# A change to a kernel

A Trainium2 kernel in raw Bass. Each change is traced through the code before it is run; then its result is given, and at the end why.

## The inputs

From the reference program:

~~~python
D_MODEL = 1024
BATCH = 1
SEQ = 1024
DEPTH = 2
BRANCH_WIDTH = 512
N_BRANCHES = 3
NORM_EPS = 1e-6
RWKV_HEADS = 8
RWKV_HEAD_DIM = 64
RWKV_WIDTH = RWKV_HEADS * RWKV_HEAD_DIM
RWKV_DECAY_LORA = 64
RWKV_AAA_LORA = 64
RWKV_VRES_LORA = 32
RWKV_GN_EPS = 64e-5
RWKV_SHIFT_SIZES = (RWKV_WIDTH, RWKV_WIDTH, RWKV_WIDTH, RWKV_DECAY_LORA, RWKV_AAA_LORA)
RWKV_SHIFT_COLS = 3 * RWKV_WIDTH + RWKV_DECAY_LORA + RWKV_AAA_LORA
GMLP_WIDTH = 512
GMLP_GROUPS = 8
GMLP_GROUP_DIM = GMLP_WIDTH // GMLP_GROUPS
GMLP_CHUNK = 128
GMLP_LN_EPS = 1e-5
MLA_HEADS = 8
MLA_Q_LORA = 384
MLA_KV_LORA = 256
MLA_NOPE = 64
MLA_ROPE = 32
MLA_V = 64
MLA_WIDTH = MLA_HEADS * MLA_V
ROPE_THETA = 10000.0
ATTN_BLOCK = 128
IN_SEG_SIZES = (RWKV_SHIFT_COLS, RWKV_WIDTH,
                GMLP_WIDTH, GMLP_WIDTH, GMLP_WIDTH,
                MLA_Q_LORA, MLA_KV_LORA, MLA_ROPE, MLA_WIDTH,
                N_BRANCHES * D_MODEL)
IN_COLS = sum(IN_SEG_SIZES)
~~~

The reference program's inputs, by name, type and shape:

~~~text
x: float32 [1, 1024, 1024]
positions: int32 [1, 1024]
w_in: float32 [2, 1024, 7968]
pre_norm: float32 [2, 1024]
post_norm: float32 [2, 1024]
rwkv_mu: float32 [2, 1664]
rwkv_w0: float32 [2, 512]
rwkv_w_up: float32 [2, 64, 512]
rwkv_a0: float32 [2, 512]
rwkv_a_up: float32 [2, 64, 512]
rwkv_k_k: float32 [2, 512]
rwkv_k_a: float32 [2, 512]
rwkv_r_k: float32 [2, 8, 64]
rwkv_ln_w: float32 [2, 512]
rwkv_ln_b: float32 [2, 512]
rwkv_v0: float32 [1, 512]
rwkv_v_down: float32 [1, 1024, 32]
rwkv_v_up: float32 [1, 32, 512]
gmlp_ln_w: float32 [2, 512]
gmlp_ln_b: float32 [2, 512]
gmlp_w_s: float32 [2, 8, 128, 128]
gmlp_b_s: float32 [2, 8, 128]
mla_q_norm: float32 [2, 384]
mla_w_uq: float32 [2, 384, 768]
mla_kv_norm: float32 [2, 256]
mla_w_ukv: float32 [2, 256, 1024]
w_branch: float32 [2, 3, 512, 1024]
w_out: float32 [2, 1024, 1024]
~~~

## The kernel

This version passes the check below. Parts that the changes do not touch are left out, as marked.

~~~python
import math
from contextlib import ExitStack
import numpy as np
import concourse.bass as bass
from concourse import mybir
F32 = mybir.dt.float32
F32R = mybir.dt.float32r
I32 = mybir.dt.int32
ACT = mybir.ActivationFunctionType
ALU = mybir.AluOpType
AX = mybir.AxisListType
P = 128
# ... lines 13 to 360 left out
                    nc.vector.tensor_scalar(fk[:, u, :], a[:, u, :], 1.0, pcol("k_a", i * 2 + u), ALU.subtract, ALU.mult).then_inc(s["f_done"], 1)
                for u in both:
                    dve.wait_ge(s["f_done"], i * 2 + u + 1)
                    dve.wait_ge(s["kk_raw"], i * 2 + u + 1)
                    k = row(mix, i * 2 + (u + 4))
                    nc.vector.scalar_tensor_tensor(k, fk[:, u, :], 1.0, k, ALU.add, ALU.mult).then_inc(s["k_done"], 1)
                for u in both:
                    dve.wait_ge(s["kk_raw"], i * 2 + u + 1)
                    dve.wait_ge(s["rn_done"], i * 2 + u + 1)
                    nc.vector.tensor_tensor(kk[:, u, :], kk[:, u, :], rn[:, u, :], ALU.mult).then_inc(s["kk_done"], 1)
                for u in both:
                    dve.wait_ge(s["vgated"], i * 2 + u + 1)
                    nc.vector.scalar_tensor_tensor(row(v, i * 2 + u), vg[:, u, :], g.pcol("flag", 0), row(mix, i * 2 + (u + 8)), ALU.mult, ALU.add)\
                        .then_inc(s["v_done"], 1)
                for u in both:
                    dve.wait_ge(s["k_done"], i * 2 + u + 1)
                    dve.wait_ge(s["v_done"], i * 2 + u + 1)
                    nc.vector.scalar_tensor_tensor(rk[:, u, :], row(mix, i * 2 + u), pcol("r_k", i * 2 + u), row(mix, i * 2 + (u + 4)),
                                                   ALU.mult, ALU.mult).then_inc(s["rk_done"], 1)
                for u in both:
                    dve.wait_ge(s["e_done"], i * 2 + u + 1)
                    nc.vector.memset(sg[:, u, :, 0:1], 0.0).then_inc(s["zeroed"], 1)
                    arj = ar[:, bass.ds(i * 2 + u, 1)].rearrange("p o c x t -> p (o c) x t")
                    nc.vector.scalar_tensor_tensor(arj[:, :, 0, :], ep[:, u, :, 0:CH], -1.0, chunks(kk[:, u, :]), ALU.mult, ALU.mult)
                    nc.vector.tensor_tensor(arj[:, :, 1, :], ep[:, u, :, 1:CH + 1], chunks(row(mix, i * 2 + u)), ALU.mult).then_inc(s["ar_done"], 1)
                for u in both:
                    dve.wait_ge(s["b_done"], i * 2 + u + 1)
                    dve.wait_ge(s["ar_done"], i * 2 + u + 1)
                    dve.wait_ge(s["rk_done"], i * 2 + u + 1)
                    nc.vector.tensor_tensor(chunks(row(mix, i * 2 + u)), em[:, u, :, 1:CH + 1], chunks(a[:, u, :]), ALU.mult)
                    nc.vector.tensor_tensor(row(decay, i * 2 + u)[:, 0:NC - 1], ep[:, u, 0:NC - 1, CH], em[:, u, 1:NC, 0], ALU.mult)
                    dve.wait_ge(s["rk_sum"], i * 2 + u + 1)
                    nc.vector.tensor_tensor(row(mix, i * 2 + (u + 8)), two(ps, 4 if u else 6), row(v, i * 2 + u), ALU.mult)\
                        .then_inc(s["step_done" if u else "first_done"], 1)
def rwkv_chunk_phase(nc, g, l, mix, ar, decay, v):
    with ExitStack() as ctx:
        def sb(name, *shape):
            return ctx.enter_context(nc.sbuf_tensor(name, [P, *shape], F32))
        bp, kp = sb("b_padded", NP, 2, CH), sb("k_padded", NP, 2, CH)
        a_in, v_in, bk_in = sb("a_in", NP, CH), sb("v_in", NP, CH), sb("bk_in", 2, NP, CH)
        am = g.y[:, 0:NP, :].rearrange("p j t -> p (j t)").rearrange("p (h x t) -> p h x t", h=NH, x=4)
        ab, xi = (mix[:, n, :].rearrange("p (h t) -> p h t", h=NH) for n in (12, 13))
        gi = sb("inverse", NH, CH)
        zm = sb("z_masked", NH, CH // 2)
        bkt, vt = sb("bk_tokens", 2, NH, HD), sb("v_tokens", NH, HD)
        bt, kt = bkt[:, 0], bkt[:, 1]
        ws, us = sb("w_in_sbuf", NH, HD), sb("u_in_sbuf", NH, HD)
        st, st2, sbd = sb("state", NP, HD), sb("state_sum", NP, HD), sb("state_diag", NP, 2, HD)
        ps = g.ps
        names = ("staged", "a_staged", "t_made", "t_ready", "a_made", "a_masked", "ab_made", "ab_ready", "g_ready", "x_made",
                 "x_ready", "z_made", "z_masked", "dg_made", "w_made", "w_ready", "u_made", "u_ready", "s_made", "state_ready",
                 "y_made", "y_ready", "unit_done", "s_added", "s_scaled")
        s = dict(zip(names, g.loop_sems(*["rc_" + n for n in names])))
        zeroed, padded, copied = g.sems("rc_zeroed rc_padded rc_v_copied")
        g.start()
        block = ctx.enter_context(nc.Block())
        bf, kf = mix[:, 0:NP, :], mix[:, NP:2 * NP, :]
        yf = bf
        def tokens(c):
            return bass.ds(c * CH, CH)
        def n_rows(lev):
            return CH if lev < 6 else HD
        def odd(ap, n):
            return ap.rearrange("p h (b two n) -> p h b two n", two=2, n=n)[:, :, :, 1, :]
        A_BANKS = (2, 6, 7)
        @block.sync
        def _(sp):
            sp.wait_ge(g.v_stored, l * 16 + 32)
            sp.sem_inc(copied, 1)
        @block.gpsimd
        def _(pool):
            nc.gpsimd.memset(bp[:, :, :, :], 0.0).then_inc(padded, 1)
            nc.gpsimd.memset(kp[:, :, :, :], 0.0).then_inc(padded, 1)
            pool.wait_ge(padded, 2)
            with pool.Fori(0, NC) as c:
                pool.wait_ge(s["a_staged"], c + 1)
                pool.wait_ge(s["a_made"], c * NH + 1)
                for half in range(2):
                    rows = slice(half * HD, half * HD + HD)
                    pool.wait_ge(s["staged"], c * 7 + 2 * half + 1)
                    nc.gpsimd.tensor_copy(bp[rows, :, half, :], bf[rows, :, tokens(c)]).then_inc(s["staged"], 1)
                    nc.gpsimd.tensor_copy(kp[rows, :, half, :], kf[rows, :, tokens(c)]).then_inc(s["staged"], 1)
                pool.wait_ge(s["staged"], c * 7 + 5)
                nc.gpsimd.tensor_copy(v_in[:, :, :], v[:, :, tokens(c)]).then_inc(s["staged"], 1)
                for n, src in enumerate((bf, kf)):
                    nc.gpsimd.tensor_copy(bk_in[:, n, :, :], src[:, :, tokens(c)]).then_inc(s["staged"], 1)
                pool.wait_ge(s["staged"], c * 7 + 8)
                pool.wait_ge(s["w_made"], c + 1)
                nc.gpsimd.tensor_copy(a_in[:, :, :], ar[:, :, bass.ds(c, 1), 0, :].rearrange("p j o t -> p j (o t)")).then_inc(s["a_staged"], 1)
        @block.tensor
        def _(pe):
            ident = g.con("ident")
            with pe.Fori(0, NC) as c:
                def token_major():
                    pe.wait_ge(s["staged"], c * 7 + 8)
                    pe.wait_ge(s["w_ready"], c + 1)
                    pe.wait_ge(s["u_ready"], c + 1)
                    for bank, tiles in ((5, v_in), (3, bk_in[:, 0]), (4, bk_in[:, 1])):
                        for j in range(NP):
                            mm = nc.tensor.transpose(ps[:, bank, j * P:(j + 1) * P], tiles[:, j, :], ident)
                        mm.then_inc(s["t_made"], 1)
                def transpose_a(q):
                    pe.wait_ge(s["a_masked"], c * NH + 4 * q + 5)
                    pe.wait_ge(s["s_added" if q else "y_ready"], c + 1)
                    for h in range(4 * q, 4 * q + 4):
                        mm = nc.tensor.transpose(ps[:, q, (h % 4) * CH:(h % 4 + 1) * CH], am[:, h, 0, :], ident)
                    mm.then_inc(s["ab_made"], 1)
                pe.wait_ge(s["staged"], c * 7 + 5)
                for h in range(NH):
                    if h >= 3:
                        pe.wait_ge(s["a_masked"], c * NH + h - 1)
                    bank = A_BANKS[h % 3]
                    moving = ar[:, h // 2, bass.ds(c, 1), :, :].rearrange("p o x t -> p (o x t)")
                    nc.tensor.matmul(ps[:, bank, 0:2 * CH], bp[:, h // 2, h % 2, :], moving, start=True, stop=True)
# ... lines 475 to 481 stand in the diff
                    pe.wait_ge(s["t_ready"], c * 3 + 4)
                    pe.wait_ge(s["state_ready"], c + 1)
                    for j in range(NP):
                        nc.tensor.matmul(ps[:, 4, j * P:(j + 1) * P], a_in[:, j, :], sbd[:, j, :, :].rearrange("p h i -> p (h i)"),
                                         start=j == 0, stop=False, skip_group_check=True)
                    for h in range(NH):
                        mm = nc.tensor.matmul(ps[:, 4, h * HD:(h + 1) * HD], am[:, h, 2, :], vt[:, h, :], start=False, stop=h == NH - 1,
                                              skip_group_check=True)
                    mm.then_inc(s["w_made"], 1)
                def make_xz(lev, q):
                    n = 1 << lev
                    pe.wait_ge(s["g_ready"], c * 14 + 2 * (lev - 1) + q + 2)
                    for h in range(4 * q, 4 * q + 4):
                        mm = nc.tensor.transpose(ps[:, 6 + q, (h % 4) * CH:(h % 4 + 1) * CH], gi[:, h, :], ident)
                    mm.then_inc(s["x_made"], 1)
                    if lev == 1:
                        pe.wait_ge(s["ab_ready"], c * 2 + q + 2)
                    for h in range(4 * q, 4 * q + 4):
                        mm = nc.tensor.matmul(ps[0:n_rows(lev), q, (h % 4) * HD:(h % 4 + 1) * HD], ab[:, h, 0:n_rows(lev)],
                                              odd(gi[:, h:h + 1, :], n).rearrange("p o b n -> p (o b) n"), start=True, stop=True)
                    mm.then_inc(s["z_made"], 1)
                def make_dg(lev, q):
                    pe.wait_ge(s["z_masked"], c * 12 + 2 * (lev - 1) + q + 2)
                    pe.wait_ge(s["x_ready"], c * 12 + 2 * (lev - 1) + q + 2)
                    for h in range(4 * q, 4 * q + 4):
# ... lines 507 to 514 stand in the diff
                        make_w()
                    else:
                        make_dg(lev - 1, 1)
                    make_dg(lev, 0)
                    make_xz(lev, 1)
                make_dg(6, 1)
                for j in range(NP):
                    nc.tensor.matmul(ps[:, 0, j * P:(j + 1) * P], sbd[:, j, :, :].rearrange("p h i -> p (h i)"),
                                     ar[:, j, bass.ds(c, 1), 1, :].rearrange("p o t -> p (o t)"), start=j == 0, stop=False,
                                     skip_group_check=True)
                def y_part(values, which, last):
                    for h in range(NH):
                        rows = slice((h % 2) * HD, (h % 2) * HD + HD)
                        mm = nc.tensor.matmul(ps[rows, 0, (h // 2) * P:(h // 2 + 1) * P], values[:, h, :], am[:, h, which, :],
                                              start=False, stop=last, skip_group_check=True)
                    return mm
                def s_part(tok, values, first):
                    for h in range(NH):
                        rows = slice((h % 2) * HD, (h % 2) * HD + HD)
                        mm = nc.tensor.matmul(ps[rows, 1, (h // 2) * HD:(h // 2 + 1) * HD], tok[:, h, :], values[:, h, :],
                                              start=first and h < 2, stop=not first, skip_group_check=True)
                    return mm
                y_part(vt, 3, False)
                pe.wait_ge(s["w_ready"], c + 2)
                pe.wait_ge(s["g_ready"], c * 14 + 15)
                for h in range(NH):
                    mm = nc.tensor.matmul(ps[:, 5, h * HD:(h + 1) * HD], gi[:, h, :], ws[:, h, :], start=True, stop=True)
                mm.then_inc(s["u_made"], 1)
                s_part(kt, vt, True)
                pe.wait_ge(s["u_ready"], c + 2)
                s_part(bt, us, False).then_inc(s["s_made"], 1)
                y_part(us, 1, True).then_inc(s["y_made"], 1)
        @block.scalar
        def _(act):
            with act.Fori(0, NC) as c:
                def copy_a(q):
                    act.wait_ge(s["ab_made"], c * 2 + q + 2)
                    nc.scalar.activation(ab[:, 4 * q:4 * q + 4, :].rearrange("p h t -> p (h t)"), ps[:, q, :], ACT.Copy).then_inc(s["ab_ready"], 1)
                copy_a(0)
                act.wait_ge(s["t_made"], c * 3 + 2)
                nc.scalar.activation(vt[:, :, :].rearrange("p h i -> p (h i)"), ps[:, 5, :], ACT.Copy).then_inc(s["t_ready"], 1)
                for n in range(2):
                    act.wait_ge(s["t_made"], c * 3 + n + 3)
                    nc.scalar.activation(bkt[:, n, :, :].rearrange("p h i -> p (h i)"), ps[:, 3 + n, :], ACT.Copy).then_inc(s["t_ready"], 1)
                copy_a(1)
                for lev in range(6):
                    if lev == 1:
                        act.wait_ge(s["w_made"], c + 2)
                        nc.scalar.activation(ws[:, :, :].rearrange("p h i -> p (h i)"), ps[:, 4, :], ACT.Copy).then_inc(s["w_ready"], 1)
                    for q in range(2):
                        act.wait_ge(s["x_made"], c * 12 + 2 * lev + q + 2)
                        nc.scalar.activation(xi[:, 4 * q:4 * q + 4, :].rearrange("p h t -> p (h t)"), ps[:, 6 + q, :], ACT.Copy)\
                            .then_inc(s["x_ready"], 1)
                act.wait_ge(s["u_made"], c + 2)
                nc.scalar.activation(us[:, :, :].rearrange("p h i -> p (h i)"), ps[:, 5, :], ACT.Copy).then_inc(s["u_ready"], 1)
                act.wait_ge(s["y_made"], c + 2)
                nc.scalar.activation(yf[:, :, tokens(c)], ps[:, 0, :].rearrange("p (j t) -> p j t", j=NP), ACT.Copy).then_inc(s["y_ready"], 1)
        @block.vector
        def _(dve):
            nc.vector.memset(st[:, :, :], 0.0).then_inc(zeroed, 1)
            nc.vector.memset(decay[:, :, NC - 1:NC], 0.0).then_inc(zeroed, 1)
            nc.vector.memset(sbd[:, :, :, :], 0.0).then_inc(zeroed, 1)
            dve.wait_ge(zeroed, 3)
            amask = g.con("amask")
            with dve.Fori(0, NC) as c:
                for h in range(NH):
                    dve.wait_ge(s["a_made"], c * NH + h + 2)
                    if h == 0:
                        dve.wait_ge(s["y_made"], c + 1)
                    nc.vector.tensor_tensor(am[:, h, :, :].rearrange("p x t -> p (x t)"), ps[:, A_BANKS[h % 3], :], amask, ALU.mult)\
                        .then_inc(s["a_masked"], 1)
                for q in range(2):
                    heads = slice(4 * q, 4 * q + 4)
                    dve.wait_ge(s["a_masked"], c * NH + 4 * q + 5)
                    nc.vector.tensor_tensor(gi[:, heads, :], am[:, heads, 0, :], bc(g.con("unit").unsqueeze(1), P, 4, CH), ALU.mult)\
                        .then_inc(s["unit_done"], 1)
                    dve.wait_ge(s["unit_done"], c * 2 + q + 2)
                    nc.vector.tensor_tensor(gi[:, heads, :], gi[:, heads, :], bc(g.con("ident").unsqueeze(1), P, 4, CH), ALU.add)\
                        .then_inc(s["g_ready"], 1)
                def mask_z(lev, q):
# ... lines 595 to 899 left out
def attention_phase(nc, g, l, lat, kr, v):
    with ExitStack() as ctx:
# ... lines 902 to 912 left out
        names = ("q_made", "k_made", "q_ready", "turn", "q_turned", "odd_turn", "odd_q_turned", "k_ready", "s_made", "masked", "maxed", "negated", "exped", "t_made",
# ... lines 914 to 930 left out
        def _(pe):
            ident = g.con("ident")
            with pe.Fori(0, NP) as j:
# ... lines 934 to 964 left out
                def turn(m):
# ... lines 966 to 969 left out
                    for n in range(groups[m]):
# ... lines 971 to 976 left out
                        mm.then_inc(s["t_made"], 1)
# ... lines 978 to 1002 left out
        def _(act):
            with act.Fori(0, NP) as j:
# ... lines 1005 to 1011 left out
                for m in range(UN):
# ... lines 1013 to 1015 left out
                    if m >= 2:
                        act.wait_ge(s["t_made"], j * GT + sum(groups[:m - 1]) + 1)
# ... lines 1018 to 1035 left out
        def _(dve):
# ... lines 1037 to 1039 left out
            with dve.Fori(0, NP) as j:
# ... lines 1041 to 1055 left out
                def turned_blocks(m):
                    c = unit[m][1]
                    for n in range(groups[m]):
                        dve.wait_ge(s["t_made"], j * GT + sum(groups[:m]) + n + 2)
# ... lines 1060 to 1141 left out
        def units(engine, unit, before=lambda n: None):
# ... lines 1143 to 1249 left out
        update = {}
# ... lines 1251 to 1559 left out
~~~

## The check

Each version is built for the chip and then run in the instruction-level simulator with its race detector on. The run must end, and the outputs must be finite and agree with the reference within bounds. A version can fail by a data race, a semaphore race, a deadlock, NaN or inf, wrong values, a read of memory that it has not written, or a refusal by the build. The simulator fills memory that was never written with NaN and refuses most reads of bytes that still belong to an earlier tile. The race detector takes semaphore waits and drains, with what follows from them, as order. Queue order serves between TensorE's matmuls and transposes, except in the row-tile case below; on another engine it does not order a compute instruction's write after an earlier compute instruction's read, whatever the distance. It also counts as data races, when nothing orders them, two engines on one PSUM bank and 32-partition quadrant, reads included; two matmuls from different row tiles of one tiling mode into one bank and quadrant; and two Pool instructions in which different Q7 cores both read or both write the same 16 partitions, the cores being counted from each operand's start partition. A wait on an engine's compute instruction covers its earlier compute instructions. Most reads of SBUF or PSUM bytes last written under another tensor's name are refused, padding included.

## Change 1, to the kernel above

~~~diff
--- before.py
+++ after.py
@@ -475,7 +475,7 @@
                     nc.tensor.matmul(ps[:, bank, 2 * CH:4 * CH], kp[:, h // 2, h % 2, :], moving, start=True, stop=True).then_inc(s["a_made"], 1)
                     if h == 5:
                         transpose_a(0)
-                        token_major()
+                token_major()
                 transpose_a(1)
                 def make_w():
                     pe.wait_ge(s["a_staged"], c + 2)
@@ -507,8 +507,6 @@
                         mm = nc.tensor.matmul(ps[0:n_rows(lev), 2 + q, (h % 4) * HD:(h % 4 + 1) * HD], xi[:, h, 0:n_rows(lev)], zm[:, h, :],
                                               start=True, stop=True)
                     mm.then_inc(s["dg_made"], 1)
-                for q in range(2):
-                    pe.wait_ge(s["ab_ready"], c * 2 + q + 2)
                 for lev in range(1, 7):
                     make_xz(lev, 0)
                     if lev == 1:
~~~

### Trace

1. The diff, in order.
 - Hunk 1: `token_major()` leaves the `h == 5` branch and runs after the whole `for h in range(NH)` loop, before `transpose_a(1)`. It touches PSUM banks 5, 3 and 4, reads `v_in` and `bk_in`, waits on `staged`, `w_ready` and `u_ready`, and increments `t_made`.
 - Hunk 2: two PE waits on `ab_ready` before the `lev` loop are removed. They touch `ab` and banks 0 and 1.

2. Semaphore base. Pool's first trip waits `a_staged` at `c + 1`, which is 1 at c=0, before anything increments it. So each loop semaphore starts at 1. Trip c of the A loop takes `a_made` from 8c+1 to 8c+9. Pool adds 7 to `staged` per trip: four padded copies, one for `v_in` and two for `bk_in`.

3. Hunk 2: does any access lose its order without the two waits? `make_xz(1, 0)` still has `pe.wait_ge(s["ab_ready"], c * 2 + q + 2)` under `if lev == 1`, which is 2 at c=0 and met by `copy_a(0)`. It stands before the matmul that reads `ab` and writes bank 0. `make_xz(1, 1)` waits for 3, met by `copy_a(1)`, before it writes bank 1. The level-1 transposes into banks 6 and 7 wait for `g_ready`. DVE issues the increments of `g_ready` after all eight mask multiplies, so reads of banks 2, 6 and 7 are covered.

4. Bank 3 after hunk 2: `make_dg(1, 1)` writes it, and ACT reads the bk tokens from it. `make_w()` comes earlier on PE and waits `t_ready` at `c * 3 + 4`, that is all three copies. `make_dg(1, 0)` writes bank 2, already covered. The removed waits were redundant here.

5. Hunk 1: can the new place deadlock? At c=0 `token_major` needs `staged` 8. Pool reaches 8 after its seven copies and needs only `a_made` 1 and `a_staged` 1 for them. `w_ready` and `u_ready` at `c + 1` are previous-trip values. ACT's order `copy_a(0)`, vt, bk, `copy_a(1)` matches PE's order `transpose_a(0)`, `token_major`, `transpose_a(1)`. The A matmuls for h=6 and 7 need `a_masked` 6 and 7 at most (h-1 gives 5 and 6), supplied by DVE without help from `token_major`. No cycle closes.

6. Banks 3, 4 and 5 at the new place: earlier writers and readers of the previous trip are held by the same `w_ready` and `u_ready` waits, and the last `make_dg(6, 1)` result in bank 3 is followed by DVE's `g_ready` at `c * 14 + 15`, awaited by PE before `u_made`. That is unaffected by the move.

7. Who keeps Pool from overwriting `v_in` and `bk_in` while `token_major` still reads them? Pool's trip c waits `pool.wait_ge(s["a_made"], c * NH + 1)`. For c=1 this is 9, the increment of h=7 in trip 0. In the old order `token_major` of trip 0 preceded h=6 and h=7 on PE, so that increment covered its transposes. In the new order the twelve transposes are issued after h=7, so 9 says nothing about them.

8. Do Pool's other waits cover them? In trip 1 before the `v_in` copy, Pool waits `a_staged` 2 (its own), and `staged` 8, 10 and 12 (its own). The wait `pool.wait_ge(s["w_made"], c + 1)` stands at a trip's end. In trip 0 it asks for 1, the starting value. In trip 1 it asks for 2, the w of trip 0, but only after `nc.gpsimd.tensor_copy(v_in[:, :, :], ...)` and both `bk_in` copies.

9. Does PE's own side order it? `token_major` of trip 0 waits `staged` 8, which orders Pool's trip-0 writes before the reads, not the reads before the trip-1 writes. Middle trip c=4: Pool waits `a_made` 33, the h=7 of trip 3, and the last awaited `w_made` was 4, the w of trip 2. The `token_major` of trip 3 remains unordered. Each trip from the second on has the hole, the last included.

10. The Trainium skill's overview says that engines run in parallel and synchronise only through semaphores, so the four padded copies Pool performs between the wait and the `v_in` write give time but no order. `bp` and `kp` stay safe, because the A matmuls that read them end at h=7.

11. Weighing: hunk 2 closes. Hunk 1 leaves Pool's writes of `v_in` and `bk_in` in trip c+1 unordered with PE's transposes of trip c. The values would probably come out right in time order, but the detector goes by semaphores and should report a read-write conflict in SBUF, first at c=1 on `v_in`. The forecast is a data race.

Verdict before the run: it fails with a data race (chance of passing: 5 in 100).

### Result

The version failed with a data race.

~~~text
RaceCondition: Single-core race (core 0)
WRITE(v_in) without proper synchronization with prior op READ(v_in) which is PE instruction #749, but this WRITE is only synchronized with PE instructions through #748.
Prior Instruction I-1498 :  PE Matmult wait:S[s17]>=R[PE_tmp_1472] out=[dt.float32@ps_set+2560:[[4096, 128], [1, 128]]] in=[dt.float32@consts_set:[[2441, 128], [1, 128]], dt.float32@v_in_set:[[512, 128], [1, 128]]] start_tensor_calc=True stop_tensor_calc=True is_transpose=True tile_size=(128, 128) tile_position=(0, 0) 
Current Instruction I-1394 :  PL TensorCopy out=[dt.float32@v_in_set:[[512, 128], [1, 512]]] in=[dt.float32@v_set:R[Pool_tmp_1395][[4096, 128], [1024, 4], [1, 128]]]  update:S[s0]++1
~~~

## Trying a fix

Step 7 found this fault. PE instruction #749 is a `token_major` transpose reading `v_in` into bank 5 (offset 2560); Pool's `v_in` copy I-1394 is ordered only through #748. Moving Pool's `w_made` wait ahead of that copy covers `v_in` and both `bk_in` copies.

~~~diff
--- before.py
+++ after.py
@@ -442,9 +442,9 @@
                     nc.gpsimd.tensor_copy(kp[rows, :, half, :], kf[rows, :, tokens(c)]).then_inc(s["staged"], 1)
                 pool.wait_ge(s["staged"], c * 7 + 5)
+                pool.wait_ge(s["w_made"], c + 1)
                 nc.gpsimd.tensor_copy(v_in[:, :, :], v[:, :, tokens(c)]).then_inc(s["staged"], 1)
                 for n, src in enumerate((bf, kf)):
                     nc.gpsimd.tensor_copy(bk_in[:, n, :, :], src[:, :, tokens(c)]).then_inc(s["staged"], 1)
                 pool.wait_ge(s["staged"], c * 7 + 8)
-                pool.wait_ge(s["w_made"], c + 1)
                 nc.gpsimd.tensor_copy(a_in[:, :, :], ar[:, :, bass.ds(c, 1), 0, :].rearrange("p j o t -> p j (o t)")).then_inc(s["a_staged"], 1)
         @block.tensor
~~~

In trip c the wait `c + 1` needs the w of trip c-1, which PE issues after that trip's `token_major`, so all twelve transposes are covered. That w needs only `a_staged` from Pool's previous trip, so no cycle closes, and trip 0 passes on the starting 1. `a_in` stays guarded by the earlier wait. The risk left is a race that the first one hid; semaphore counts are unchanged. Chance of passing: 92 in 100.

The patched version passed the check.

The run confirms that no race is left, on `v_in` or `bk_in`, with both hunks in; it was not run on a chip, and hunk 2 was never tested alone. The patch orders more than needed: Pool's next copies into `v_in` and `bk_in` can no longer overlap PE's work between `token_major` and the end of `make_w`.

## Why change 1 failed

The check's own rule decides: only semaphore waits and drains, with what follows from them, order Pool's write after PE's read. Before the change the `h == 5` place of `token_major()` gave that order, through the `a_made` increment of h=7 that Pool awaits.

On a chip the overview page of the Trainium skill calls unsynchronized concurrent access to the same memory a real hazard, so harm is possible there; whether the copies would overtake the transposes is not run.

The trace in hindsight. The forecast was right, and step 7 decided it. Recounting gives 8, 10 and 12 for `staged`, 33 and 4 at c=4, and twelve transposes, as stated. The result settles the pair on `v_in`; `bk_in`, which steps 7 and 11 also blame, is not named by the message, but the repair covers it. Step 11's "The values would probably come out right" is a guess at timing, not run. Step 6 leans on left-out DVE lines for the last bank 3 reader. The patched version keeps hunk 2's removal, consistent with steps 3 and 4.

To carry over. When reads move later on an engine, find each other engine that reuses their buffers and check that some semaphore increment on a compute instruction or a drain, which it waits for before the reuse, still comes after those reads.
